# A change to a kernel

A Trainium2 kernel in raw Bass. Each change is traced through the code before it is run; then its result is given, and at the end why.

## The inputs

From the reference program:

~~~python
D_MODEL = 1024
BATCH = 1
SEQ = 1024
DEPTH = 1
CHUNK = 64
POOL_WIDTH = D_MODEL // 2
POOL_WINDOWS = (2, 4, 8, 16)
N_POOL_GROUPS = len(POOL_WINDOWS)
POOL_GROUP = POOL_WIDTH // N_POOL_GROUPS
ATTN_WIDTH = D_MODEL - POOL_WIDTH
HEAD_DIM = 64
N_HEADS = ATTN_WIDTH // HEAD_DIM
Q_BLOCK = 128
IN_WIDTH = POOL_WIDTH + 3 * ATTN_WIDTH + N_HEADS
N_EXPERTS = 32
TOP_K = 4
D_EXPERT = D_MODEL
SWIGLU_LIMIT = 7.0
SWIGLU_ALPHA = 1.702
EXPERT_BLOCK = 128
RMS_EPS = 1e-5
kernel_name = 'hybrid_pool_fox_moe_block'
_drawn_inputs = setup_inputs
def setup_inputs(seed: int = 0) -> dict:
    key = jax.random.key(seed)
    ks = jax.random.split(key, 16)
    f32 = jnp.float32
    L = DEPTH
    def nrm(k, shape, scale):
        return jax.random.normal(k, shape, f32) * scale
    return {
        'x': nrm(ks[0], (BATCH, SEQ, D_MODEL), 1.0),
        'g_mix': 1.0 + nrm(ks[1], (L, D_MODEL), 0.05),
        'w_in': nrm(ks[2], (L, D_MODEL, IN_WIDTH), D_MODEL ** -0.5),
        'b_forget': 2.0 + nrm(ks[3], (L, N_HEADS), 0.5),
        'w_pool': nrm(ks[4], (L, N_POOL_GROUPS, POOL_GROUP, POOL_GROUP), POOL_GROUP ** -0.5),
        'pool_scale': 1.0 + nrm(ks[5], (L, POOL_WIDTH), 0.1),
        'w_out': nrm(ks[6], (L, D_MODEL, D_MODEL), D_MODEL ** -0.5),
        'g_ffn': 1.0 + nrm(ks[7], (L, D_MODEL), 0.05),
        'w_router': nrm(ks[8], (L, D_MODEL, N_EXPERTS), D_MODEL ** -0.5),
        'b_router': nrm(ks[9], (L, N_EXPERTS), 0.01),
        'w_up': nrm(ks[10], (L, N_EXPERTS, D_MODEL, 2 * D_EXPERT), D_MODEL ** -0.5),
        'b_up': nrm(ks[11], (L, N_EXPERTS, 2 * D_EXPERT), 0.01),
        'w_down': nrm(ks[12], (L, N_EXPERTS, D_EXPERT, D_MODEL), D_EXPERT ** -0.5),
        'b_down': nrm(ks[13], (L, N_EXPERTS, D_MODEL), 0.01),
        'g_final': 1.0 + nrm(ks[14], (D_MODEL,), 0.05),
    }
def setup_inputs(seed=0):
    import zlib
    import numpy as np
    out = dict(_drawn_inputs(seed))
    spreads = {}
    factors = {'b_up': 8.0, 'b_down': 8.0}
    for name, (base, spread) in spreads.items():
        noise = np.random.default_rng([zlib.crc32(name.encode()), seed]).standard_normal(out[name].shape)
        drawn = base * np.exp(spread * noise) if base else spread * noise
        out[name] = __import__('jax').numpy.asarray(drawn.astype(out[name].dtype))
    for name, factor in factors.items():
        out[name] = (out[name] * factor).astype(out[name].dtype)
    return out
~~~

## The kernel

This version passes the check below. Parts that the changes do not touch are left out, as marked.

~~~python
from contextlib import ExitStack, nullcontext
import numpy as np
import concourse.bass as bass
from concourse import mybir
F32 = mybir.dt.float32
F32R = mybir.dt.float32r
BF16 = mybir.dt.bfloat16
I32 = mybir.dt.int32
U32 = mybir.dt.uint32
ALU = mybir.AluOpType
ACT = mybir.ActivationFunctionType
AX = mybir.AxisListType
P = 128
D = 1024
S = 1024
KT = D // P
NT = S // P
PW = 512
NG = 4
PAD = 16
AW = 512
HD = 64
NH = AW // HD
# ... lines 24 to 29 left out
CW = 512
# ... lines 31 to 33 left out
ITEMS = 64
# ... lines 35 to 38 left out
ROW = D + NE
class Map:
    def __init__(self, nc, at, end):
        self.nc, self.at, self.end = nc, at, end
    def take(self, name, shape, dt, at=None):
        size = 1
        for n in shape[1:]:
            size *= n
        size *= 2 if dt == BF16 else 4
        off = self.at if at is None else at
        if at is None:
            self.at += (size + 31) // 32 * 32
            assert self.at <= self.end, (name, self.at, self.end)
        return self.nc.alloc_sbuf_tensor_at(name, shape, dt, offset=off)
def build(nc, x, g_mix, w_in, b_forget, w_pool, pool_scale, w_out, g_ffn, w_router, b_router,
          w_up, b_up, w_down, b_down, g_final, ident_in, out):
    ctx = ExitStack()
    with ctx:
        def sem(name):
# ... lines 58 to 66 stand in the diff
        keep = Map(nc, (nc.sbuf_base + 31) // 32 * 32, nc.sbuf_usable_end)
        raw_at = keep.at
        raw = [keep.take(f"weights{i}", [P, KT, CW], F32) for i in range(NCH)]
        raw_r = [keep.take(f"weights{i}_r", [P, KT, CW], F32R, at=raw_at + 4 * KT * CW * i) for i in range(NCH)]
        yp_hi = keep.take("y_pool_hi", [P, 4, S], F32R, at=raw_at + 4 * KT * CW * 2)
        ya_hi = keep.take("y_attn_hi", [P, 4, S], F32R, at=raw_at + 4 * KT * CW * 3)
        h_rest = keep.take("h_t_rest", [P, KT, S], F32R, at=raw_at + 4 * KT * CW * 4)
# ... lines 74 to 77 left out
        top = keep.at
# ... lines 79 to 82 left out
        psum = [ps[:, i * 512:(i + 1) * 512] for i in range(8)]
# ... lines 84 to 86 left out
        def cols(w, c0, n=CW):
            return w[:, c0:c0 + n].rearrange("(k p) n -> p k n", p=P)
        def item_chunk(e, c):
            w, c0 = (w_up, (0, D, CW, D + CW)[c]) if c < 4 else (w_down, (c - 4) * CW)
            return w[0, bass.ds(e, 1), :, c0:c0 + CW].rearrange("e (k p) n -> p (e k) n", p=P)
        w_in0 = w_in[0]
        w_out0 = w_out[0]
# ... lines 94 to 101 stand in the diff
        m = phase()
        m.end = attn_end
        h_at = m.at
        hT = m.take("h_t", [P, KT, S], F32)
        hT_r = m.take("h_t_r", [P, KT, S], F32R, at=h_at)
        x_at = m.at
        xt = [m.take(f"xt{i}", [P, D], F32) for i in range(2)]
# ... lines 109 to 119 stand in the diff
        wf_rest = m.take("w_f_rest", [P, KT, NH], F32R)
        psc = m.take("pool_scale_col", [P, NG], F32)
        bfc = m.take("b_forget_col", [NH, 1], F32)
        rc = m.take("rcount", [P, PAD], F32)
        sqj = m.take("square_dump", [P, D], BF16)
        ssq = m.take("ssq", [P, NT], F32)
        rst = m.take("rstd", [P, 2 * NT], F32)
        N_V, N_U, N_Q, GRP = 0, NT, NT + 8, NT + 24
# ... lines 128 to 142 left out
        s_wf = sem("w_f_split")
        s_wi = [sem(f"w_in_landed{i}") for i in range(4)]
        s_wo = [sem(f"w_out_landed{i}") for i in range(2)]
        W_SLOT, REST_SLOT = (0, 1, 2, 1), (None, 3, 0, 3)
# ... lines 147 to 152 stand in the diff
        s_fx = sem("neg_log_f_done")
        s_nc = sem("neg_c_stored")
        s_rc = sem("rcount_set")
        s_uv = sem("pool_dve")
        s_pm = sem("pool_product")
        s_pe = sem("pool_evacuated")
        s_ps = [sem(f"pool_stored{i}") for i in range(2)]
        s_id = sem("identity_bf16")
        POOL_DONE = []
        count = 4
        for g in range(NG):
            count += (g + 1) + 3
# ... lines 165 to 170 stand in the diff
                if c >= 2:
                    act.wait_ge(s_g, 8 * (c - 1))
                for q in range(4):
                    act.activation(quarter(raw_r[REST_SLOT[c]], q), quarter(raw[W_SLOT[c]], q), ACT.Copy).then_inc(s_va, 1)
            def w_rest(dve, c):
                rest = raw_r[REST_SLOT[c]]
                for q in range(4):
                    dve.wait_ge(s_va, 4 * (c - 1) + q + 1)
                    dve.tensor_tensor(quarter(rest, q), quarter(raw[W_SLOT[c]], q), quarter(rest, q).bitcast(F32),
                                      ALU.subtract).then_inc(s_vb, 1)
            def w_round(act, c):
                for q in range(4):
                    act.wait_ge(s_vb, 4 * (c - 1) + q + 1)
                    act.activation(quarter(raw_r[W_SLOT[c]], q), quarter(raw[W_SLOT[c]], q), ACT.Copy).then_inc(s_vc, 1)
            def h_round_copy(act, i):
                act.wait_ge(s_g, i + 1)
                tok = slice(i * P, (i + 1) * P)
                act.activation(h_rest[:, :, tok], hT[:, :, tok], ACT.Copy).then_inc(s_ha, 1)
            def h_take_rest(dve, i):
                dve.wait_ge(s_ha, i + 1)
                tok = slice(i * P, (i + 1) * P)
                dve.tensor_tensor(h_rest[:, :, tok], hT[:, :, tok], h_rest[:, :, tok].bitcast(F32),
                                  ALU.subtract).then_inc(s_hb, 1)
            def h_round(act, i):
# ... lines 195 to 208 stand in the diff
                sp.dma_start(ident[:], ident_in).then_inc(s_c, 16)
                sp.dma_start(grow[:], g_mix.to_broadcast([P, D])).then_inc(s_c, 16)
                sp.dma_start(xt[1][:], x_rows[P:2 * P, :]).then_inc(s_x[1], 16)
                sp.dma_start(raw[0][:], pro_chunks[0]).then_inc(s_wi[0], 16)
                for i in range(2, NT):
# ... lines 214 to 220 stand in the diff
                sp.dma_start(bfc[:], b_forget.rearrange("o h -> h o"), allow_slow_non_contiguous=True).then_inc(s_c2, 16)
                sp.dma_start(psc[:], pool_scale[0].rearrange("(g p) -> p g", p=P),
# ... lines 223 to 234 stand in the diff
                pool.memset(one[:], 1.0).then_inc(s_eps, 1)
# ... lines 236 to 255 stand in the diff
                eng.wait_ge(s_g, n + 1)
                if N_U <= n < N_Q:
                    g, half = divmod(n - N_U, 2)
                    if g >= 2:
# ... lines 260 to 274 stand in the diff
                def squares(i):
                    act.wait_ge(s_x[i % 2], 16 * (i // 2 + 1))
                    if i >= 1:
# ... lines 278 to 280 left out
                    act.activation(rst[:, i:i + 1], ssq[:, i:i + 1], ACT.Sqrt, bias=epsb[:],
                                   scale=1.0 / D).then_inc(s_sq, 1)
                squares(0)
                for i in range(NT):
# ... lines 285 to 287 left out
                    act.activation(hT[:, 0:4, i * P:(i + 1) * P],
                                   psum[4][:].rearrange("p (k t) -> p k t", k=4), ACT.Copy).then_inc(s_he[0], 1)
                    if i % 2 == 1:
                        evac(act, i - 1)
# ... lines 292 to 302 left out
                act.activation(wf_r[:], wf[:], ACT.Copy).then_inc(s_wf, 1)
# ... lines 304 to 307 left out
                act.activation(identb[:], ident[:], ACT.Copy).then_inc(s_id, 1)
                act.wait_ge(s_fv, 3)
                act.activation(fln[:], fabs[:], ACT.Exp, scale=-1.0).then_inc(s_fa, 1)
                act.wait_ge(s_fa, 1)
                act.activation(fln[:], fln[:], ACT.Ln, bias=one[0:NH, :]).then_inc(s_fa, 1)
                def pool_out(g):
                    for half in range(2):
                        act.wait_ge(s_pm, 2 * g + half + 1)
                        if g >= 2 and half == 0:
# ... lines 317 to 333 stand in the diff
                def norm(i):
                    dve.wait_ge(s_sq, 2 * i + 2)
                    dve.reciprocal(rst[:, NT + i:NT + i + 1], rst[:, i:i + 1]).then_inc(s_rs, 1)
# ... lines 337 to 339 left out
                    dve.scalar_tensor_tensor(out=xn[i % 2][:], in0=xt[i % 2][:], scalar=rst[:, NT + i:NT + i + 1],
                                             in1=grow[:], op0=ALU.mult, op1=ALU.mult).then_inc(s_xn, 1)
                norm(0)
                for i in range(NT):
# ... lines 344 to 348 left out
                    if i % 2 == 0 and i >= 2:
                        evac(dve, i - 1)
# ... lines 351 to 356 left out
                dve.tensor_tensor(wf_rest[:], wf[:], wf_r[:].bitcast(F32), ALU.subtract).then_inc(s_wf, 1)
# ... lines 358 to 362 left out
                for half in range(2):
                    dve.wait_ge(s_f, half + 1)
                    dve.tensor_scalar(fz[:, half * 512:half * 512 + 512], psum[6 + half][0:NH, :], bfc[:], None,
                                      ALU.add).then_inc(s_fv, 1)
                dve.wait_ge(s_fv, 2)
                dve.scalar_tensor_tensor(out=fabs[:], in0=fz[:], scalar=-1.0, in1=fz[:],
                                         op0=ALU.mult, op1=ALU.max).then_inc(s_fv, 1)
                def forget_cumulate():
                    dve.wait_ge(s_fa, 2)
                    dve.scalar_tensor_tensor(out=fabs[:], in0=fz[:], scalar=0.0, in1=fln[:],
                                             op0=ALU.min, op1=ALU.subtract).then_inc(s_fv, 1)
                    dve.wait_ge(s_fv, 4)
                    dve.tensor_scalar(fln[:], fabs[:], -1.0, None, ALU.mult).then_inc(s_fx, 1)
                    dve.wait_ge(s_fx, 1)
                    dve.tensor_tensor_scan(negc[:], fln[:], fln[:], 0.0, ALU.add, ALU.max).then_inc(s_fv, 1)
                dve.wait_ge(s_rc, PAD)
                cnt = 4
                for g in range(NG):
                    evac(dve, N_U + 2 * g + 1)
                    u = ubuf[g % 2]
                    dve.wait_ge(s_ge[0], (N_U + 2 * g) // 2 + 1)
                    dve.wait_ge(s_ge[1], (N_U + 2 * g) // 2 + 1)
# ... lines 385 to 387 left out
                    for lev in range(g + 1):
                        dst = usum[lev % 2]
                        if lev >= 1:
                            dve.wait_ge(s_uv, cnt)
                        elif g >= 1:
                            dve.wait_ge(s_pm, 2 * g)
                        dve.tensor_tensor(dst[:, PAD:], src[:, PAD:], src[:, PAD - w:PAD + S - w],
                                          ALU.add).then_inc(s_uv, 1)
                        cnt += 1
                        src, w = dst, 2 * w
                    other = usum[(g + 1) % 2]
                    dve.wait_ge(s_uv, cnt)
                    dve.scalar_tensor_tensor(out=other[:, PAD:], in0=src[:, PAD:], scalar=1.0 / w,
                                             in1=u[:, PAD:], op0=ALU.mult, op1=ALU.subtract).then_inc(s_uv, 1)
                    cnt += 1
                    dve.wait_ge(s_uv, cnt)
                    dve.tensor_tensor(src[:, PAD:PAD + w - 1], src[:, PAD:PAD + w - 1], rc[:, 0:w - 1], ALU.mult).then_inc(s_uv, 1)
                    cnt += 1
                    dve.wait_ge(s_uv, cnt)
                    dve.tensor_tensor(other[:, PAD:PAD + w - 1], src[:, PAD:PAD + w - 1],
                                      u[:, PAD:PAD + w - 1], ALU.subtract).then_inc(s_uv, 1)
                    cnt += 1
# ... lines 410 to 426 stand in the diff
                    if i == 0:
                        pe.wait_ge(s_wi[0], 16)
                    pe.wait_ge(s_he[0], i + 1)
# ... lines 430 to 433 left out
                    last.then_inc(s_g, 1)
                def pool_product(g):
                    pe.wait_ge(s_uv, POOL_DONE[g])
                    if g == 0:
                        pe.wait_ge(s_fv, 2)
# ... lines 439 to 456 left out
                def split_product(o, w, w_rest, half):
                    tok = slice(half * 512, half * 512 + 512)
# ... lines 459 to 464 left out
                for half in range(2):
                    pe.wait_ge(s_hc, 4 * half + 4)
                    split_product(psum[6 + half][0:NH, :], lambda k: wf_r[:, k, :], lambda k: wf_rest[:, k, :],
                                  half).then_inc(s_f, 1)
                for n in range(N_U, GRP):
                    c, (t, half) = 1 + (n - N_U) // 8, divmod((n - N_U) % 8, 2)
# ... lines 471 to 473 left out
                    w, rest, f = raw_r[W_SLOT[c]], raw_r[REST_SLOT[c]], slice(t * P, (t + 1) * P)
                    split_product(psum[n % 4][:], lambda k: w[:, k, f], lambda k: rest[:, k, f], half).then_inc(s_g, 1)
                    if half == 1 and n >= N_U + 5 and (n - N_U - 5) // 2 < NG:
                        pool_product((n - N_U - 5) // 2)
        m = phase()
        m.end = attn_end
        ya_at = m.at
# ... lines 481 to 493 stand in the diff
        gfr = m.take("g_ffn_row", [P, D], F32)
        mix_end = m.at - 4 * (4 * S + D)
        s_mc = sem("mix_consts")
        s_oh = sem("out_proj_rounded")
        s_ol = sem("out_proj_rest_done")
        QT = 2 * NT
        ORDER = (7, 0, 6, 1, 5, 2, 4, 3)
# ... lines 501 to 507 stand in the diff
        s_rr = sem("row_sum_inv_done")
        s_Pn = [sem("prob_low_normed"), sem("prob_high_normed")]
        s_T = sem("prob_transposed")
        s_E = [sem("pt_even_done"), sem("pt_odd_done")]
        s_O = sem("attn_product")
# ... lines 513 to 522 left out
            first, tiles = 3 * (n // 2) + 2 * (n % 2), tile_of(n)[1] + 1
            return [(first + b, 4 * b, min(4, tiles - 4 * b)) for b in range(1 if n % 2 else 2)]
        def product_number(h2, g):
            return 4 * h2 + list(PRODUCT_AT.values()).index(g)
# ... lines 527 to 552 stand in the diff
                    for n in range(QT):
                        w = min(tile_of(n)[1] + 1, 4) * P
                        pool.wait_ge(s_rr, QT * j + n + 1)
                        pool.tensor_tensor(prob(n)[:, 0:w], prob(n)[:, 0:w], rrs[:, n:n + 1].to_broadcast([P, w]),
                                           ALU.mult).then_inc(s_Pn[0], 1)
            def evac_pt(eng, j, n, parity):
                h2, qi = tile_of(n)
                for tb, k0, blocks in banks(n):
# ... lines 561 to 568 stand in the diff
                    else:
                        eng.tensor_copy(dst, src).then_inc(s_E[1], 1)
            @block.scalar
            def _(act):
# ... lines 573 to 575 left out
                def exp(j, n):
                    w, c = (tile_of(n)[1] + 1) * P, n % QT
                    act.wait_ge(s_nm, QT * j + n + 1)
# ... lines 579 to 581 left out
                def y_out(j, h2, g):
                    o = product_number(h2, g)
                    act.wait_ge(s_O, NPROD * j + NPROD + o + 1)
                    r = HD * h2
                    act.activation(ya[r:r + HD, bass.ds(j, 1), g * 2 * P:(g + 1) * 2 * P],
                                   psum[7][0:HD, 0:2 * P].unsqueeze(1), ACT.Copy).then_inc(s_Oy, 1)
                exp(0, 0)
                with act.Fori(0, NH // 2) as j:
                    for n in range(QT):
# ... lines 591 to 602 left out
                    act.activation(yp_hi[:, bass.ds(j, 1), :], ypool[:, bass.ds(j, 1), :], ACT.Copy).then_inc(s_oh, 1)
                    for half in range(2):
                        act.wait_ge(s_wo[half], 16)
                        q = bass.ds(j * 2, 2)
                        act.activation(raw_r[half][:, q, :], raw[4 + half][:, q, :], ACT.Copy).then_inc(s_oh, 1)
            @block.vector
            def _(dve):
                dve.sem_inc(s_E[1], 1)
                def neg_max(j, n):
                    w, c = (tile_of(n)[1] + 1) * P, n % QT
                    dve.wait_ge(s_S, QT * j + n + 1)
                    dve.tensor_reduce(nmx[:, c:c + 1], logits_at(n)[:, 0:w], AX.X, ALU.max,
                                      negate=True).then_inc(s_nm, 1)
                def norm(j, n):
                    w, c = (tile_of(n)[1] + 1) * P, n % QT
                    dve.wait_ge(s_P, QT * j + n + 5)
                    dve.reciprocal(rrs[:, c:c + 1], rsm[:, c:c + 1]).then_inc(s_rr, 1)
                    if n % 2 == 0:
                        dve.wait_ge(s_rr, QT * j + n + 1)
                        dve.tensor_scalar(prob(n)[:, 512:w], prob(n)[:, 512:w], rrs[:, c:c + 1], None,
                                          ALU.mult).then_inc(s_Pn[1], 1)
# ... lines 624 to 626 left out
                with dve.Fori(0, NH // 2) as j:
                    for n in range(QT):
                        if n + 2 < QT:
                            norm(j, n + 1)
                            neg_max(j, n + 2)
                        elif n + 2 == QT:
                            norm(j, n + 1)
                            with dve.If(j + 1 < NH // 2):
                                neg_max(j, QT)
                        else:
                            with dve.If(j + 1 < NH // 2):
                                norm(j, QT)
                                neg_max(j, QT + 1)
                        evac_pt(dve, j, n, 1)
                    dve.wait_ge(s_oh, 3 * j + 1)
                    dve.tensor_tensor(yp_lo[:, bass.ds(j, 1), :], ypool[:, bass.ds(j, 1), :],
                                      yp_hi[:, bass.ds(j, 1), :].bitcast(F32), ALU.subtract).then_inc(s_ol, 1)
                    for half in range(2):
                        dve.wait_ge(s_oh, 3 * j + half + 2)
                        q = bass.ds(j * 2, 2)
                        dve.tensor_tensor(raw_r[4 + half][:, q, :], raw[4 + half][:, q, :], raw_r[half][:, q, :].bitcast(F32),
                                          ALU.subtract).then_inc(s_ol, 1)
            @block.tensor
# ... lines 650 to 666 stand in the diff
                        pe.wait_ge(s_E[tb % 2], TB // 2 * j + tb // 2 + 1)
                        if k0 == 0:
                            pe.wait_ge(s_Pn[0], QT * j + n + 1)
                        else:
                            pe.wait_ge(s_Pn[1], NT * j + n // 2 + 1)
                        for b in range(blocks):
                            last = pe.transpose(psum[5 + tb % 2][:, b * P:(b + 1) * P],
                                                prob(n)[:, (k0 + b) * P:(k0 + b + 1) * P], ident[:])
                        last.then_inc(s_T, 1)
                def product(j, h2, g):
                    last_step = NT * h2 + max(ORDER.index(2 * g), ORDER.index(2 * g + 1))
                    for e in range(2):
                        pe.wait_ge(s_E[e], TB // 2 * j + 1 + (banks_until(last_step) + 1 - e) // 2)
                    pe.wait_ge(s_Oy, NPROD * j + product_number(h2, g) + 1)
# ... lines 681 to 687 stand in the diff
                logits(0, 1)
                with pe.Fori(0, NH // 2) as j:
                    for n in range(QT):
                        if n + 2 < QT:
                            logits(j, n + 2)
                        else:
                            with pe.If(j + 1 < NH // 2):
                                logits(j, n + 2)
                        transposes(j, n)
                        for h2 in range(2):
                            if n - NT * h2 in PRODUCT_AT:
                                product(j, h2, PRODUCT_AT[n - NT * h2])
# ... lines 700 to 707 left out
        m2 = Map(nc, mix_end + 4 * (4 * S + D), late_at)
# ... lines 709 to 783 left out
        part = m.take("last_part", [NE, ITEMS], F32)
# ... lines 785 to 789 left out
        with nc.Block() as block:
# ... lines 791 to 803 left out
            def _(pool):
# ... lines 805 to 830 left out
                for i in range(NT):
# ... lines 832 to 834 left out
                    pool.dma_start(h2g_d[i * P:(i + 1) * P, 0:D], h2r[i % 4][:]).then_inc(s_hs[i % 4], 16)
                pool.wait_ge(s_gv, 4)
                pool.tensor_tensor(ohg[:], ohe[:], gat[:].unsqueeze(3).to_broadcast([P, NT, TOPK, NE]),
                                   ALU.mult).then_inc(s_go, 1)
                pool.wait_ge(s_gv, 5)
                pool.dma_start(h2g_d.rearrange("(i p) r -> p i r", p=P)[:, :, D:ROW], gall[:]).then_inc(s_gs, 16)
# ... lines 841 to 845 left out
            def _(act):
                def norm(i):
# ... lines 848 to 854 left out
                    act.activation(tiny[:, 4:5], tiny[:, 3:4], ACT.Sqrt, bias=epsb[:], scale=1.0 / D).then_inc(s_xs, 1)
                def h2_t(i):
                    for b in range(2):
                        act.wait_ge(s_tt, 2 * i + b + 1)
                        act.activation(h2t[:, 4 * b:4 * b + 4, :], psum[4 + b][:].rearrange("p (k t) -> p k t", k=4),
                                       ACT.Copy).then_inc(s_te, 1)
                def round_y(i):
                    tok = slice(i * P, (i + 1) * P)
                    act.activation(ya_hi[:, :, tok], ya[:, :, tok], ACT.Copy).then_inc(s_yh, 1)
# ... lines 864 to 877 left out
                act.activation(bdn_r[:], bdn[:], ACT.Copy).then_inc(s_bh, 1)
            @block.vector
            def _(dve):
# ... lines 881 to 885 left out
                def rest_y(i):
                    tok = slice(i * P, (i + 1) * P)
                    dve.wait_ge(s_yh, i + 1)
                    dve.tensor_tensor(ya_lo[:, :, tok], ya[:, :, tok], ya_hi[:, :, tok].bitcast(F32),
                                      ALU.subtract).then_inc(s_yl, 1)
# ... lines 891 to 897 left out
                def norm(i):
# ... lines 899 to 901 left out
                    dve.scalar_tensor_tensor(out=h2r[i % 4][:], in0=x2[i % 4][:], scalar=tiny[:, 5:6], in1=gfr[:],
                                             op0=ALU.mult, op1=ALU.mult).then_inc(s_h2, 1)
# ... lines 904 to 935 left out
                dve.tensor_tensor(ex[:], top8[:, :, 0:TOPK], top8[:, :, 0:1].to_broadcast([P, NT, TOPK]),
                                  ALU.subtract).then_inc(s_gl, 1)
# ... lines 938 to 955 left out
                dve.tensor_tensor(gat[:], ex[:], gsum[:, :, 1:2].to_broadcast([P, NT, TOPK]), ALU.mult).then_inc(s_gv, 2)
# ... lines 957 to 996 left out
            def _(pe):
                pe.wait_ge(s_mc, 32)
                def out_proj(i, half, between):
                    tok = slice(i * P, (i + 1) * P)
                    if i == 0:
                        pe.wait_ge(s_ol, 3 * NH // 2)
# ... lines 1003 to 1068 left out
        m.at, m.end = moe_at, late_at
        xg = m.take("xg", [P, KT, SLOTS], F32)
        rows = [m.take(f"xg_rows{b}", [P, ROW], F32) for b in range(2)]
# ... lines 1072 to 1089 left out
        BLK = (P, SLOTS - P)
# ... lines 1091 to 1118 left out
        with nc.Block() as block:
# ... lines 1120 to 1143 left out
            def _(pool):
                for b in range(2):
                    pool.memset(rows[b][:], 0.0).then_inc(s_z, 1)
# ... lines 1147 to 1174 left out
            def x_evac(eng, i, parity):
                for r in range(parity, 4, 2):
                    eng.wait_ge(s_xt, 4 * i + r + 1)
                    for b in range(2):
                        dst = xg[:, 2 * r:2 * r + 2, b * P:b * P + BLK[b]]
# ... lines 1180 to 1186 left out
            def _(act):
# ... lines 1188 to 1191 left out
                def round_copy(i, c):
                    act.wait_ge(s_raw[c], 16 * i + 16)
                    for q in range(4):
                        act.activation(quarter(wlo[c - 4], q), quarter(raw[c], q), ACT.Copy).then_inc(s_wa, 1)
                def round_chunk(i, c):
                    for q in range(4):
                        act.wait_ge(s_wb, 8 * i + 4 * (c - 4) + q + 1)
                        act.activation(quarter(raw_r[c], q), quarter(raw[c], q), ACT.Copy).then_inc(s_wc, 1)
                def round_hidden(i, part):
                    act.wait_ge(s_hf, 2 * i + part + 2)
                    act.activation(uh[:, 4 * part:4 * part + 4, :], hid[:, 4 * part:4 * part + 4, 0:P], ACT.Copy).then_inc(s_uh, 1)
                def sigmoids(i, w):
                    for part, c in enumerate(GLU):
                        act.wait_ge(s_evd, 4 * i + c + 1)
                        act.activation(sg[:, :, 0:w], gl[:, :, 0:w], ACT.Sigmoid, scale=ALPHA).then_inc(s_sg, 1)
# ... lines 1207 to 1217 left out
                def y_evac(i, w):
# ... lines 1219 to 1246 left out
                    for half in range(2):
                        for b in range(2):
# ... lines 1249 to 1252 left out
                            act.activation(yr[b][0:BLK[b], half * 512:(half + 1) * 512],
                                           psum[4 + 2 * half + b][0:BLK[b], :], ACT.Copy,
                                           scale=gc[0:BLK[b], b:b + 1]).then_inc(s_ye, 1)
# ... lines 1256 to 1264 left out
            def _(dve):
# ... lines 1266 to 1270 left out
                def position_col(i):
                    e = dve.value_load(tab[0:1, bass.ds(i, 1)], min_val=0, max_val=NE - 1)
                    dve.wait_ge(s_ip, i + 1)
                    dve.tensor_scalar(pcol[:].unsqueeze(2), posm[:, :, bass.ds(e, 1)], tbf[:, bass.ds(i, 1)], None,
                                      ALU.subtract).then_inc(s_pc, 1)
# ... lines 1276 to 1286 left out
                def x_in(i):
# ... lines 1288 to 1290 left out
                    for b in range(2):
                        dve.tensor_copy(gn[0:BLK[b], b:b + 1], rows[b][0:BLK[b], bass.ds(e + D, 1)]).then_inc(s_gn, 1)
                    x_evac(dve, i, 1)
                def weight_rest(i, c):
                    for q in range(4):
                        dve.wait_ge(s_wa, 8 * i + 4 * (c - 4) + q + 1)
                        dve.tensor_tensor(quarter(wlo[c - 4], q), quarter(raw[c], q), quarter(wlo[c - 4], q).bitcast(F32),
                                          ALU.subtract).then_inc(s_wb, 1)
                def hidden_rest(i, part):
                    dve.wait_ge(s_uh, 2 * i + part + 1)
                    h = slice(4 * part, 4 * part + 4)
                    dve.tensor_tensor(ul[:, h, :], hid[:, h, 0:P], uh[:, h, :].bitcast(F32), ALU.subtract).then_inc(s_ul, 1)
                def evac(i, w, c, e):
                    dve.wait_ge(s_pd, i * NCH + (c + 1))
                    part = c // 2
                    if c in GLU:
                        dve.wait_ge(s_hf, 2 * i + part + 1)
                        for t in range(4):
                            last = dve.tensor_scalar(gl[:, t, 0:w], psum[2 * (c % 2) + t // 2][:, (t % 2) * w:(t % 2 + 1) * w],
                                                     bup[:, 4 * part + t, bass.ds(e, 1)], LIMIT, ALU.add, ALU.min)
                        last.then_inc(s_evd, 1)
                        return
                    for t in range(4):
                        last = dve.tensor_scalar(ln_[:, t, 0:w], psum[2 * (c % 2) + t // 2][:, (t % 2) * w:(t % 2 + 1) * w],
                                                 bup[:, KT + 4 * part + t, bass.ds(e, 1)], LIMIT + 1.0, ALU.add, ALU.min)
                    last.then_inc(s_evd, 1)
                    dve.wait_ge(s_evd, 4 * i + c + 1)
                    dve.scalar_tensor_tensor(out=tm[:, :, 0:w], in0=ln_[:, :, 0:w], scalar=1.0 - LIMIT, in1=gl[:, :, 0:w],
                                             op0=ALU.max, op1=ALU.mult).then_inc(s_tm, 1)
                    dve.wait_ge(s_tm, 2 * i + part + 1)
                    dve.wait_ge(s_sg, 2 * i + part + 1)
                    dve.tensor_tensor(hid[:, 4 * part:4 * part + 4, 0:w], tm[:, :, 0:w], sg[:, :, 0:w],
                                      ALU.mult).then_inc(s_hf, 1)
# ... lines 1324 to 1327 left out
                def item(i, w):
# ... lines 1329 to 1332 left out
                    if w == P:
                        dve.tensor_copy(selx[:], pme[:, bass.ds(e, 1)].to_broadcast([P, P])).then_inc(s_bs, 1)
# ... lines 1335 to 1360 left out
            def _(pe):
# ... lines 1362 to 1395 left out
                def down(i, w, x_next):
# ... lines 1397 to 1403 left out
                    for part in range(2):
                        pe.wait_ge(s_hf, 2 * i + part + 2)
# ... lines 1406 to 1421 left out
                def split_down(i):
                    for part in range(2):
                        pe.wait_ge(s_ul, 2 * i + part + 1)
# ... lines 1425 to 1501 left out
        with nc.Block() as block:
            @block.sync
            def _(sp):
                for i in range(NT):
                    sp.dma_start(ac[i][:], acc_d[i * P:(i + 1) * P, :]).then_inc(s_fl[i], 16)
                    if i == 0:
                        sp.dma_start(gfin[:], g_final.unsqueeze(0).to_broadcast([P, D])).then_inc(s_gf, 16)
# ... lines 1509 to 1513 left out
            def _(act):
                for i in range(NT):
# ... lines 1516 to 1520 left out
                    act.activation(fs[:, NT + i:NT + i + 1], fs[:, i:i + 1], ACT.Sqrt, bias=epsb[:], scale=1.0 / D).then_inc(s_fa2, 1)
            @block.vector
            def _(dve):
                dve.wait_ge(s_gf, 16)
                for i in range(NT):
# ... lines 1526 to 1528 left out
                    dve.scalar_tensor_tensor(out=oo[i][:], in0=ac[i][:], scalar=fs[:, 2 * NT + i:2 * NT + i + 1],
                                             in1=gfin[:], op0=ALU.mult, op1=ALU.mult).then_inc(s_fo, 1)
# ... lines 1531 to 1545 left out
~~~

## The check

Each version is built for the chip and then run in the instruction-level simulator with its race detector on. The run must end, and the outputs must be finite and agree with the reference within bounds. A version can fail by a data race, a semaphore race, a deadlock, NaN or inf, wrong values, a read of memory that it has not written, or a refusal by the build. The simulator fills memory that was never written with NaN and refuses most reads of bytes that still belong to an earlier tile.

## Change 1, to the kernel above

~~~diff
--- before.py
+++ after.py
@@ -58,9 +58,9 @@
             return ctx.enter_context(nc.semaphore(name))
         x_rows = x.rearrange("b s d -> (b s) d")
         out_rows = out.rearrange("b s d -> (b s) d")
-        qk_d = nc.dram_tensor("qk_d", [2, AW, S], F32).ap()
+        qk_d = nc.dram_tensor("qk_d", [2, 2, AW, S], F32).ap()
         v_d = nc.dram_tensor("v_d", [S, AW], F32).ap()
-        negc_d = nc.dram_tensor("negc_d", [NH, S], F32).ap()
+        negc_d = nc.dram_tensor("negc_d", [NH, 2, S], F32).ap()
         yp_d = nc.dram_tensor("yp_d", [PW, S], F32).ap()
         h2g_d = nc.dram_tensor("h2g_d", [S, ROW], F32).ap()
         acc_d = nc.dram_tensor("acc_d", [S, D], F32).ap()
@@ -94,8 +94,11 @@
         pro_chunks = [cols(w_in0, PW + 2 * AW), cols(w_in0, 0), cols(w_in0, PW), cols(w_in0, PW + AW),
                       cols(w_out0, 0), cols(w_out0, CW)]
         m = Map(nc, end - 4 * 4 * S - 2 * P, end)
-        QC = [m.take(f"q_rows{i}", [P, S], F32) for i in range(2)]
-        KC = [m.take(f"k_rows{i}", [P, S], F32) for i in range(2)]
+        st_at = m.at
+        QS = [m.take(f"q_stack{i}", [P, S], F32) for i in range(2)]
+        KS = [m.take(f"k_stack{i}", [P, S], F32) for i in range(2)]
+        QS_r = [m.take(f"q_stack_r{i}", [P, S], F32R, at=st_at + 4 * S * i) for i in range(2)]
+        KS_r = [m.take(f"k_stack_r{i}", [P, S], F32R, at=st_at + 4 * S * (2 + i)) for i in range(2)]
         maskb = m.take("mask", [P, P], BF16)
         s_on = sem("attn_consts")
         attn_end = end - 4 * 4 * S - 2 * P
@@ -109,11 +112,25 @@
         xn = [m.take(f"xn{i}", [P, D], F32) for i in range(2)]
         fz, fabs, fln, negc = [m.take(f"forget_{s}", [NH, S], F32, at=x_at + 4 * D * i)
                                for i, s in enumerate(("z", "abs", "ln", "neg_c"))]
+        nch = m.take("neg_c_rounded", [NH, S], F32R, at=x_at)
+        ncl = m.take("neg_c_rest", [NH, S], F32R, at=x_at + 4 * D)
+        grow_at = m.at
         grow = m.take("g_mix_row", [P, D], F32)
+        u_at = m.at
         ubuf = [m.take(f"u{i}", [P, PAD + S], F32) for i in range(2)]
         usum = [m.take(f"u_sum{i}", [P, PAD + S], F32) for i in range(2)]
+        pout_at = m.at
         pout = [m.take(f"pool_out{i}", [P, S], F32) for i in range(2)]
+        stage_at = m.at
         stage = [m.take(f"stage{i}", [P, 512], F32) for i in range(4)]
+        stage_hi = [m.take(f"stage_rounded{i}", [P, 512], F32R, at=stage_at + 4 * 512 * i) for i in range(4)]
+        stage_lo = [m.take(f"stage_rest{i}", [P, 512], F32R, at=grow_at + 4 * 512 * i if i < 2 else None) for i in range(4)]
+        QK_ROWS = HD + 2
+        QA = [m.take(f"q_and_ones{i}", [P, S], F32, at=u_at + 4 * S * i) for i in range(2)]
+        KA = [m.take(f"k_rest_and_neg_c{i}", [P, S], F32, at=u_at + 4 * S * (2 + i)) for i in range(2)]
+        QA_r = [m.take(f"q_and_ones_r{i}", [P, S], F32R, at=u_at + 4 * S * i) for i in range(2)]
+        KA_r = [m.take(f"k_rest_and_neg_c_r{i}", [P, S], F32R, at=u_at + 4 * S * (2 + i)) for i in range(2)]
+        VH = [m.take(f"v_head{i}", [P, NT, HD], F32, at=pout_at + 4 * NT * HD * i) for i in range(2)]
         wp = m.take("w_pool_sb", [P, NG, P], F32)
         wf = m.take("w_f", [P, KT, NH], F32)
         wf_r = m.take("w_f_r", [P, KT, NH], F32R)
@@ -147,6 +164,11 @@
         s_g = sem("proj_group")
         s_ge = [sem("proj_even_evacuated"), sem("proj_odd_evacuated")]
         s_st = [sem(f"proj_stored{i}") for i in range(4)]
+        s_qh = sem("qk_rounded")
+        s_ql = sem("qk_rest_done")
+        s_nh = sem("neg_c_rounded_done")
+        s_nl = sem("neg_c_rest_done")
+        s_ld = [sem(f"head_landed{i}") for i in range(2)]
         s_f = sem("forget_logits")
         s_fv = sem("forget_dve")
         s_fa = sem("forget_act")
@@ -165,6 +187,16 @@
             POOL_DONE.append(count)
         def quarter(t, q):
             return t[:, 2 * q:2 * q + 2, :]
+        def load_head(sp, h, s):
+            q = bass.ds(h * HD, HD)
+            for part in range(2):
+                sp.dma_start(QS[s][part * HD:(part + 1) * HD], qk_d[0, part, q]).then_inc(s_ld[s], 16)
+            for part in range(2):
+                sp.dma_start(KS[s][part * HD:(part + 1) * HD], qk_d[1, 0, q]).then_inc(s_ld[s], 16)
+            sp.dma_start(QA[s][0:HD], qk_d[0, 0, q]).then_inc(s_ld[s], 16)
+            sp.dma_start(KA[s][0:HD], qk_d[1, 1, q]).then_inc(s_ld[s], 16)
+            sp.dma_start(KA[s][HD:QK_ROWS], negc_d[bass.ds(h, 1)].rearrange("h a s -> (h a) s")).then_inc(s_ld[s], 16)
+            sp.dma_start(VH[s][:], v_d[:, q].rearrange("(k p) d -> p k d", p=P)).then_inc(s_ld[s], 16)
         with nc.Block() as block:
             def w_round_copy(act, c):
                 act.wait_ge(s_wi[c], 16)
@@ -195,14 +227,20 @@
                 act.wait_ge(s_hb, i + 1)
                 tok = slice(i * P, (i + 1) * P)
                 act.activation(hT_r[:, :, tok], hT[:, :, tok], ACT.Copy).then_inc(s_hc, 1)
-            def store(sp, n, slot):
-                sp.wait_ge(s_ge[n % 2], n // 2 + 1)
+            def stored_before(slot):
+                k = slot // 4
+                return 16 * min(k, 2) + 32 * max(k - 2, 0)
+            def store(sp, n):
                 if n < N_U:
-                    dst = v_d[n * P:(n + 1) * P, :]
-                else:
-                    ft, half = divmod(n - N_Q, 2)
-                    dst = qk_d[ft // 4, (ft % 4) * P:(ft % 4 + 1) * P, half * 512:half * 512 + 512]
-                sp.dma_start(dst, stage[slot % 4][:]).then_inc(s_st[slot % 4], 16)
+                    sp.wait_ge(s_ge[n % 2], n // 2 + 1)
+                    sp.dma_start(v_d[n * P:(n + 1) * P, :], stage[n % 4][:]).then_inc(s_st[n % 4], 16)
+                    return
+                ft, half = divmod(n - N_Q, 2)
+                rows, cols = slice((ft % 4) * P, (ft % 4 + 1) * P), slice(half * 512, half * 512 + 512)
+                sp.wait_ge(s_qh, n - N_Q + 1)
+                sp.dma_start(qk_d[ft // 4, 0, rows, cols], stage_hi[n % 4][:].bitcast(F32)).then_inc(s_st[n % 4], 16)
+                sp.wait_ge(s_ql, n - N_Q + 1)
+                sp.dma_start(qk_d[ft // 4, 1, rows, cols], stage_lo[n % 4][:].bitcast(F32)).then_inc(s_st[n % 4], 16)
             @block.sync
             def _(sp):
                 sp.dma_start(xt[0][:], x_rows[0:P, :]).then_inc(s_x[0], 16)
@@ -214,7 +252,7 @@
                     sp.wait_ge(s_xn, i - 1)
                     sp.dma_start(xt[i % 2][:], x_rows[i * P:(i + 1) * P, :]).then_inc(s_x[i % 2], 16)
                     if i >= 3:
-                        store(sp, i - 3, i - 3)
+                        store(sp, i - 3)
                     if i == 3:
                         sp.dma_start(raw[1][:], pro_chunks[1]).then_inc(s_wi[1], 16)
                 sp.dma_start(wf[:], cols(w_in0, PW + 3 * AW, NH)).then_inc(s_c2, 16)
@@ -223,12 +261,20 @@
                              allow_slow_non_contiguous=True).then_inc(s_c2, 16)
                 sp.dma_start(wp[:], w_pool[0].rearrange("g c d -> c g d")).then_inc(s_c2, 16)
                 for n in range(NT - 3, NT):
-                    store(sp, n, n)
+                    store(sp, n)
                 sp.dma_start(raw[2][:], pro_chunks[2]).then_inc(s_wi[2], 16)
                 sp.wait_ge(s_g, N_Q)
                 sp.dma_start(raw[1][:], pro_chunks[3]).then_inc(s_wi[3], 16)
                 for n in range(N_Q, GRP):
-                    store(sp, n, n - 8)
+                    store(sp, n)
+                    if n == N_Q + 12:
+                        for slot in range(2):
+                            sp.wait_ge(s_st[slot], stored_before(N_Q + slot + 4))
+                        sp.wait_ge(s_on, 4)
+                        sp.wait_ge(s_ps[0], 16 * NG // 2)
+                        sp.wait_ge(s_nc, 32)
+                        load_head(sp, 0, 0)
+                        load_head(sp, 1, 1)
             @block.gpsimd
             def _(pool):
                 pool.memset(epsb[:], EPS).then_inc(s_eps, 1)
@@ -236,20 +282,16 @@
                 for t in range(PAD):
                     pool.memset(rc[:, t:t + 1], 1.0 / (t + 1)).then_inc(s_rc, 1)
                 pool.wait_ge(s_rc, PAD)
-                for s in range(2):
-                    pool.memset(KC[s][HD:P], 0.0).then_inc(s_on, 1)
-                    pool.wait_ge(s_on, 3 * s + 1)
-                    pool.memset(QC[s][HD:P], 0.0).then_inc(s_on, 1)
-                    pool.wait_ge(s_on, 3 * s + 2)
-                    pool.memset(QC[s][HD:HD + 1], 1.0).then_inc(s_on, 1)
-                    pool.wait_ge(s_on, 3 * s + 3)
                 pool.memset(maskb[:], 0.0).then_inc(s_on, 1)
-                pool.wait_ge(s_on, 7)
+                pool.wait_ge(s_on, 1)
                 pool.affine_select(out=maskb[:], in_=maskb[:], pattern=[[-1, P]], compare_op=ALU.is_ge,
                                    fill=NEG, base=0, channel_multiplier=1).then_inc(s_on, 1)
                 for g in range(NG):
                     pool.wait_ge(s_pe, 2 * g + 2)
                     pool.dma_start(yp_d[g * P:(g + 1) * P, :], pout[g % 2][:]).then_inc(s_ps[g % 2], 16)
+                for s in range(2):
+                    pool.wait_ge(s_on, 2 + s)
+                    pool.memset(QA[s][HD:QK_ROWS], 1.0).then_inc(s_on, 1)
                 pool.wait_ge(s_ps[0], 16 * NG // 2)
                 pool.wait_ge(s_ps[1], 16 * NG // 2)
             def evac(eng, n):
@@ -260,15 +302,23 @@
                         eng.wait_ge(s_uv, POOL_DONE[g - 2])
                     dst = ubuf[g % 2][:, PAD + half * 512:PAD + half * 512 + 512]
                 else:
-                    slot = n if n < N_U else n - 8
-                    if slot >= 4:
-                        eng.wait_ge(s_st[slot % 4], 16 * (slot // 4))
-                    dst = stage[slot % 4][:]
-                scale = HD ** -0.5 if N_Q <= n < N_Q + 8 else 1.0
+                    if n >= 4:
+                        eng.wait_ge(s_st[n % 4], stored_before(n))
+                    dst = stage[n % 4][:]
                 if n % 2 == 0:
-                    eng.activation(dst, psum[n % 4][:], ACT.Copy, scale=scale).then_inc(s_ge[0], 1)
+                    eng.activation(dst, psum[n % 4][:], ACT.Copy).then_inc(s_ge[0], 1)
                 else:
-                    eng.tensor_scalar(dst, psum[n % 4][:], scale, None, ALU.mult).then_inc(s_ge[1], 1)
+                    eng.tensor_copy(dst, psum[n % 4][:]).then_inc(s_ge[1], 1)
+            def qk_scale(n):
+                return HD ** -0.5 if n < N_Q + 8 else 1.0
+            def qk_round(act, n):
+                act.wait_ge(s_g, n + 1)
+                act.wait_ge(s_st[n % 4], stored_before(n - 8))
+                act.activation(stage_hi[n % 4][:], psum[n % 4][:], ACT.Copy, scale=qk_scale(n)).then_inc(s_qh, 1)
+            def qk_rest(dve, n):
+                dve.wait_ge(s_qh, n - N_Q + 1)
+                dve.scalar_tensor_tensor(out=stage_lo[n % 4][:], in0=psum[n % 4][:], scalar=qk_scale(n),
+                                         in1=stage_hi[n % 4][:].bitcast(F32), op0=ALU.mult, op1=ALU.subtract).then_inc(s_ql, 1)
             @block.scalar
             def _(act):
                 act.wait_ge(s_eps, 2)
@@ -317,17 +367,25 @@
                             act.wait_ge(s_ps[g % 2], 16 * (g // 2))
                         act.activation(pout[g % 2][:, half * 512:half * 512 + 512], psum[6 + half][:], ACT.Copy,
                                        scale=psc[:, g:g + 1]).then_inc(s_pe, 1)
-                for n in range(N_U, GRP, 2):
-                    evac(act, n)
+                for n in [*range(N_U, N_Q, 2), *range(N_Q, GRP)]:
+                    if n < N_Q:
+                        evac(act, n)
+                    else:
+                        qk_round(act, n)
+                    if n == N_Q + 8:
+                        act.wait_ge(s_fv, 5)
+                        act.activation(nch[:], negc[:], ACT.Copy).then_inc(s_nh, 1)
+                    if n == N_Q + 10:
+                        act.wait_ge(s_nl, 1)
+                        act.dma_start(negc_d[:, 0, :], nch[:].bitcast(F32)).then_inc(s_nc, 16)
+                        act.dma_start(negc_d[:, 1, :], ncl[:].bitcast(F32)).then_inc(s_nc, 16)
                     if n in (N_U + 2, N_Q + 4):
                         w_round_copy(act, 2 if n < N_Q else 3)
                     if n in (N_U + 4, N_Q + 6):
                         w_round(act, 2 if n < N_Q else 3)
-                    if n >= N_U + 4 and (n - N_U - 4) // 2 < NG:
+                    if n >= N_U + 4 and n % 2 == 0 and (n - N_U - 4) // 2 < NG:
                         pool_out((n - N_U - 4) // 2)
-                act.wait_ge(s_fv, 5)
-                act.dma_start(negc_d, negc[:]).then_inc(s_nc, 16)
-                act.wait_ge(s_nc, 16)
+                act.wait_ge(s_nc, 32)
             @block.vector
             def _(dve):
                 dve.wait_ge(s_c, 32)
@@ -410,17 +468,22 @@
                     assert cnt == POOL_DONE[g]
                     if g == 1:
                         w_rest(dve, 2)
-                for n in range(N_Q + 1, GRP, 2):
-                    evac(dve, n)
+                for n in range(N_Q, GRP):
+                    qk_rest(dve, n)
                     if n == N_Q + 3:
                         forget_cumulate()
                     if n == N_Q + 5:
                         w_rest(dve, 3)
+                    if n == N_Q + 8:
+                        dve.wait_ge(s_nh, 1)
+                        dve.tensor_tensor(ncl[:], negc[:], nch[:].bitcast(F32), ALU.subtract).then_inc(s_nl, 1)
             @block.tensor
             def _(pe):
                 pe.wait_ge(s_c, 32)
                 def bank_free(n):
-                    if n >= 4:
+                    if n >= N_Q + 4:
+                        pe.wait_ge(s_ql, n - 4 - N_Q + 1)
+                    elif n >= 4:
                         pe.wait_ge(s_ge[n % 2], (n - 4) // 2 + 1)
                 def v_group(i):
                     bank_free(i)
@@ -481,13 +544,16 @@
         ya = m.take("y_attn", [P, 4, S], F32)
         ya_lo = m.take("y_attn_lo", [P, 4, S], F32R, at=ya_at)
         mix_at = m.at
-        VH = [m.take(f"v_head{i}", [P, NT, HD], F32) for i in range(2)]
         prb = [m.take(f"prob_big{i}", [P, S], F32) for i in range(2)]
         prs = [m.take(f"prob_small{i}", [P, 512], F32) for i in range(2)]
-        pt = [[m.take(f"prob_t{h}{g}", [P, 2 * g + 2, 2 * P], F32) for g in range(4)] for h in range(2)]
+        pt = [m.take(f"prob_t{g}", [P, 2 * g + 2, 2 * P], F32) for g in range(4)]
+        assert m.at <= grow_at
+        m.at = u_at + 4 * S * 4
         nmx = m.take("neg_max", [P, 16], F32)
         rsm = m.take("row_sum", [P, 16], F32)
         rrs = m.take("row_sum_inv", [P, 16], F32)
+        assert m.at <= pout_at
+        m.at = pout_at + 4 * NT * HD * 2
         yp_at = m.at
         ypool = m.take("y_pool", [P, 4, S], F32)
         yp_lo = m.take("y_pool_lo", [P, 4, S], F32R, at=yp_at)
@@ -501,7 +567,6 @@
         TB = 3 * NT
         PRODUCT_AT = {4: 3, 5: 0, 8: 2, 9: 1}
         NPROD = 8
-        s_ld = [sem(f"head_landed{i}") for i in range(2)]
         s_S = sem("logits")
         s_nm = sem("neg_max_done")
         s_P = sem("exp_done")
@@ -527,26 +592,16 @@
         with nc.Block() as block:
             @block.sync
             def _(sp):
-                def load_head(h, s):
-                    q = bass.ds(h * HD, HD)
-                    sp.dma_start(QC[s][0:HD], qk_d[0, q]).then_inc(s_ld[s], 16)
-                    sp.dma_start(KC[s][0:HD], qk_d[1, q]).then_inc(s_ld[s], 16)
-                    sp.dma_start(KC[s][HD:HD + 1], negc_d[bass.ds(h, 1), :]).then_inc(s_ld[s], 16)
-                    sp.dma_start(VH[s][:], v_d[:, q].rearrange("(k p) d -> p k d", p=P)).then_inc(s_ld[s], 16)
-                for slot in range(2):
-                    sp.wait_ge(s_st[slot], 16 * 5)
-                load_head(0, 0)
-                load_head(1, 1)
+                for slot in range(4):
+                    sp.wait_ge(s_st[slot], stored_before(GRP - 8 + slot))
                 sp.dma_start(ypool[:], yp_d.rearrange("(g p) t -> p g t", p=P)).then_inc(s_mc, 16)
                 sp.dma_start(gfr[:], g_ffn.to_broadcast([P, D])).then_inc(s_mc, 16)
-                for slot in range(4):
-                    sp.wait_ge(s_st[slot], 16 * 6)
                 for half in range(2):
                     sp.dma_start(raw[4 + half][:], pro_chunks[4 + half]).then_inc(s_wo[half], 16)
                 with sp.Fori(0, NH // 2 - 1) as j:
                     for s in range(2):
                         sp.wait_ge(s_O, NPROD * j + NPROD + 4 * (s + 1))
-                        load_head(2 * j + 2 + s, s)
+                        load_head(sp, 2 * j + 2 + s, s)
             @block.gpsimd
             def _(pool):
                 with pool.Fori(0, NH // 2) as j:
@@ -561,8 +616,8 @@
                     if tb % 2 != parity:
                         continue
                     eng.wait_ge(s_T, TB * j + 6 + tb + 1)
-                    eng.wait_ge(s_O, NPROD * j + product_number(h2, qi // 2) + 1)
-                    dst = pt[h2][qi // 2][:, k0:k0 + blocks, (qi % 2) * P:(qi % 2 + 1) * P]
+                    eng.wait_ge(s_O, NPROD * j + product_number(h2, qi // 2) + 5)
+                    dst = pt[qi // 2][:, k0:k0 + blocks, (qi % 2) * P:(qi % 2 + 1) * P]
                     src = psum[5 + parity][:, 0:blocks * P].rearrange("p (k t) -> p k t", t=P)
                     if parity == 0:
                         eng.activation(dst, src, ACT.Copy).then_inc(s_E[0], 1)
@@ -650,17 +705,19 @@
             def _(pe):
                 pe.sem_inc(s_T, 6)
                 pe.sem_inc(s_O, NPROD)
-                pe.wait_ge(s_on, 8)
+                pe.wait_ge(s_on, 4)
                 def logits(j, n):
                     h2, qi = tile_of(n)
                     if n % NT == 0:
-                        pe.wait_ge(s_ld[h2], 64 * j + 64 * (n // QT + 1))
+                        pe.wait_ge(s_ld[h2], 128 * j + 128 * (n // QT + 1))
                     pe.wait_ge(s_P, QT * j + n + (3 if n % 2 else 1))
                     w, o = (qi + 1) * P, logits_at(n)
                     for c0 in range(0, w, 512):
                         c1 = min(c0 + 512, w)
-                        pe.matmul(o[:, c0:c1], QC[h2][:, qi * P:(qi + 1) * P], KC[h2][:, c0:c1],
-                                  start=True, stop=c1 < w)
+                        keys, q = slice(c0, max(c1, c0 + 256)), slice(qi * P, (qi + 1) * P)
+                        pe.matmul(o[:, keys], QS_r[h2][:, q], KS_r[h2][:, keys], start=True, stop=False)
+                        pe.matmul(o[:, keys], QA_r[h2][0:QK_ROWS, q], KA_r[h2][0:QK_ROWS, keys],
+                                  start=False, stop=c1 < w)
                     pe.matmul(o[:, w - P:w], identb[:], maskb[:], start=False, stop=True).then_inc(s_S, 1)
                 def transposes(j, n):
                     for tb, k0, blocks in banks(n):
@@ -681,7 +738,7 @@
                     last_k = 2 * g + 1
                     for k in range(last_k + 1):
                         c = P if k == last_k else 0
-                        last = pe.matmul(psum[7][0:HD, c:2 * P], VH[h2][:, k, :], pt[h2][g][:, k, c:2 * P],
+                        last = pe.matmul(psum[7][0:HD, c:2 * P], VH[h2][:, k, :], pt[g][:, k, c:2 * P],
                                          start=(k == 0), stop=(k == last_k))
                     last.then_inc(s_O, 1)
                 logits(0, 0)
~~~

### Trace

1. Hunks in order.
   - `qk_d` gains a hi/rest axis and `negc_d` becomes `[NH, 2, S]`.
   - QC/KC become `QS`/`KS` with F32R names on the same bytes.
   - New overlays: `nch`/`ncl` on the forget rows, `stage_lo` partly on `grow`, `QA`/`KA` on the u buffers, `VH` on `pout`.
   - New semaphores are `s_qh`, `s_ql`, `s_nh`, `s_nl`, and `s_ld` moves out.
   - `load_head` issues 8 DMAs. `store` and `stored_before` change, and heads 0 and 1 load in the first block.
   - Pool memsets shrink to the mask and the `QA` ones.
   - `qk_round` (ACT) and `qk_rest` (DVE) replace the evacuations for n>=16. `bank_free` changes.
   - The attention map has one `pt` per g. The evac threshold becomes +5, `s_ld` counts 128, and logits use F32R pairs over at least 256 keys.

2. Stage slots: does `stored_before` count right? Each slot gets two v stores (32) and four q/k pairs (32 each). n=16 waits `stored_before(8)`=32, n=20 waits 64, n=28 waits 128. The final wait is `stored_before(24)`=160, which is 32+128. The wait precedes the write to `stage_hi`, and `qk_rest` follows `s_qh`, so both stage halves are free. For v, n=4..7 wait 16. All counts agree.

3. PSUM banks 0-3. ACT reads bank n%4, then DVE reads it after `dve.wait_ge(s_qh, n - N_Q + 1)`, so no two readers meet. PE n=20 waits `s_ql`>=1, the rest of n=16. n=19 waits `s_ge[1]`>=8, which is `evac(15)`, the last odd one. `qk_rest` takes one PSUM input and one SBUF input, which is legal. The dtypes out are 4-byte in SBUF.

4. Deadlock in the first block? ACT at n=18 runs `pool_out(3)`, needing the product PE issues after n=19. That group needs only `evac(15)`, which DVE runs before any `qk_rest`. DVE's g=3 waits `s_pm`>=6, the product after n=17, which needs `s_ge[1]`>=7. At n=20 ACT makes the chunk 3 copy and DVE takes the rest after `qk_rest(21)`. ACT has issued `qk_round(21)` and `(22)` before `w_round`, and PE group 22 needs `s_ql`>=3. That chain moves.

5. Forget rows. ACT at n=24 waits `s_fv`>=5 and writes `nch` over `fz`. `fz` was last read by the operation that made `s_fv` 4. DVE writes `ncl` over `fabs`, whose last reader raised `s_fx`, awaited before the scan. ACT at n=26 waits `s_nl` and sends two DMAs, so 32 is the full count. ACT waits 32 before the block ends, so source bytes at `x_at` are not reused early.

6. First head loads, issued by SP after store 28. Heads 0 and 1 need q rows from n=16,17 and k rows from n=24,25, all in slots 0 and 1. The wait is `stored_before(20)`=128, covering three q/k pairs. Could store 28 help slot 0 reach 128 early? Its issue follows `s_qh`>=13, and ACT reached that only after `s_st[0]`>=128. Slot 1 has nothing later issued. The v stores in slots 2 and 3 were awaited at 32 by `qk_round(18)` and `(19)`, which SP follows through `s_qh`. `s_nc` 32 covers the forget rows.

7. Destination bytes. `QA`/`KA` take 16384 bytes of the 16640 of ubuf and usum. Is the last pool product finished? SP waits `s_on`>=4. Pool raises it to 4 only after `s_pe`>=8, so after ACT read product 3, so after PE's last usum read. The ones memset on partitions 64-65 sits behind the same wait, and no DMA overwrites those rows. Two `VH` of 2048 bytes are exactly `pout[0]`, whose last store (g=2) makes `s_ps[0]` 32, awaited. `stage_lo[0:2]` covers `grow`, read last by the norms, and PE's groups depend on `s_xn`-ordered data.

8. Map of attention, base B. `grow_at` is B+32768+8192+8192 = B+49152. The new map is 16384+8192+4096+20480 = 49152, so the first assert holds with equality. Small columns end at u_at+16384+192, below `pout_at` at u_at+16640. `ypool` starts at B+73984 and ends at B+90368, gfr ends at B+94464, which matches `mix_end` plus its constant. Old end: B+94400, so growth is 64 bytes. `ypool` covers `pout[1]`, `stage` and the new `stage_lo` tiles. SP waits 160 on all four slots first, and Pool waited `s_ps`.

9. First-block space. It grows 4096 bytes: 90368 after `stage_lo`, then 2048+768+32+32+64+2048+32+64 gives B+95456. That is 992 above the attention map, under the same `attn_end`. The fixed allocations and `end` are left out, so the total cannot be formed. It remains a small risk.

10. Head loads counted: QS 2, KS 2, QA 1, KA 2, VH 1 = 8, so 128 per head. PE waits `128 * j + 128 * (n // QT + 1)`: 128 at j=0, 256 for n=16. The next load on a slot starts only after that head's four products, after which no logits of that head remain.

11. Shared `pt`. Product 8j+pn reuses the tile of product 8j+pn-4. With the initial 8, its completion is 8j+pn+5, the new threshold. At j=0 head 0 needs 5..8, met by the start value; head 1 needs 9..12. Does it block? Evac n=8 (g=3) needs the product at n=4, n=9 (g=0) that at n=5, n=12 (g=2) that at n=8, n=13 (g=1) that at n=9. All are issued before those transposes. The ACT lines placing `y_out` and PE's tail products are left out; nothing printed makes a cycle.

12. Logits. QS times KS is (q_hi+q_rest)·k_hi. QA times KA adds q_hi·k_rest plus the rounded and rest rows of neg c. Only q_rest·k_rest drops out, which is tiny. Row 65 of both is written, so K=66 has no unwritten row. Keys at w=128 are 0:256, at w=640 are 512:768, inside one bank and inside S. Only `0:w` is read. The start flag clears the bank once, and both following matmuls accumulate.

13. Do the F32R names read rounded data? `QS_r` bytes arrive by DMA of values written as F32R, and 1.0 is exact. The dtypes agree between DRAM and tile, so no DMA casts. The Trainium skill does not say that a builder refuses such a name on DMA-filled bytes.

14. No fault follows from the printed lines. The riskiest access is the early load of `QA`/`KA` over the pool buffers, closed by `sp.wait_ge(s_on, 4)` behind Pool's wait on `s_pe`. The remaining doubt is first-block space and a builder rule on F32R operands. The forecast is that the version passes.

Verdict before the run: it passes the check (chance of passing: 80 in 100).

### Result

The version read memory that it had not written, or went out of bounds.

~~~text
RuntimeError: Attempt to read data for sbuf tensor q_stack_r0_72 (id: 29) accessed memory that's potentially conflicting with
  - q_stack0_68 (line 52, 
~~~

## Trying a fix

The message, cut after its first entry, says that a read of `q_stack_r0` met bytes belonging to `q_stack0`. `load_head` writes `QS[s]` by DMA, in two halves of 64 rows, yet the change makes `logits` read `QS_r[h2]`, a second tensor on the same bytes that no instruction writes. `KS_r`, `QA_r` and `KA_r` have the same slip, the ones rows included. Elsewhere, as with `hT_r`, an instruction first writes the F32R name in place. A repair can supply that write after all 8 DMAs and before PE reads. DVE can do it: heads 0 and 1 before its loop, slot 0 after step 13, slot 1 at the iteration's end.

~~~diff
--- before.py
+++ after.py
@@ -572,4 +572,5 @@
         s_P = sem("exp_done")
         s_rr = sem("row_sum_inv_done")
+        s_hr = [sem(f"head_rounded{i}") for i in range(2)]
         s_Pn = [sem("prob_low_normed"), sem("prob_high_normed")]
         s_T = sem("prob_transposed")
@@ -664,4 +665,11 @@
             def _(dve):
                 dve.sem_inc(s_E[1], 1)
+                def take_head(s, loads, ones_end):
+                    dve.wait_ge(s_ld[s], loads)
+                    for to, frm, r in ((QS_r, QS, P), (KS_r, KS, P), (QA_r, QA, ones_end), (KA_r, KA, QK_ROWS)):
+                        dve.tensor_copy(to[s][0:r], frm[s][0:r]).then_inc(s_hr[s], 1)
+                dve.wait_ge(s_on, 4)
+                for s in range(2):
+                    take_head(s, 128, QK_ROWS)
                 def neg_max(j, n):
                     w, c = (tile_of(n)[1] + 1) * P, n % QT
@@ -694,4 +702,7 @@
                                 neg_max(j, QT + 1)
                         evac_pt(dve, j, n, 1)
+                        if n == QT - 3:
+                            with dve.If(j + 1 < NH // 2):
+                                take_head(0, 128 * j + 256, HD)
                     dve.wait_ge(s_oh, 3 * j + 1)
                     dve.tensor_tensor(yp_lo[:, bass.ds(j, 1), :], ypool[:, bass.ds(j, 1), :],
@@ -702,4 +713,6 @@
                         dve.tensor_tensor(raw_r[4 + half][:, q, :], raw[4 + half][:, q, :], raw_r[half][:, q, :].bitcast(F32),
                                           ALU.subtract).then_inc(s_ol, 1)
+                    with dve.If(j + 1 < NH // 2):
+                        take_head(1, 128 * j + 256, HD)
             @block.tensor
             def _(pe):
@@ -710,5 +723,5 @@
                     h2, qi = tile_of(n)
                     if n % NT == 0:
-                        pe.wait_ge(s_ld[h2], 128 * j + 128 * (n // QT + 1))
+                        pe.wait_ge(s_hr[h2], 4 * j + 4 * (n // QT + 1))
                     pe.wait_ge(s_P, QT * j + n + (3 if n % 2 else 1))
                     w, o = (qi + 1) * P, logits_at(n)
~~~

Each head now gives four F32R writes, which PE awaits as 4, 8, 12 and 16; the values are already rounded, so they stay. The ones rows are copied once and keep the F32R name. Slot 0 needs the product at PE step 9 and serves logits at step 14. Slot 1 needs the tail products, whose left-out lines are a deadlock risk. One more risk is ownership of bytes by partition in `QA`; another is a fault that the first one hid. Chance of passing: 73 in 100.

The patched version passed the check.

The run confirms the ownership fault, and its end shows that slot 1's guess at left-out tail products made no deadlock. The DVE copies rewrite already rounded values, so the patch quiets the check rather than changing a result; no chip run was made. DVE now waits for each load, and PE waits for four copies per head.

## Why change 1 failed

The rule comes from the check's text: the simulator refuses most reads of bytes that another tensor last wrote, and sharing an address does not share ownership. Before the change the DMAs wrote `QC` and `KC`, and the matmuls read the same names.

The q/k and neg c values were stored from F32R outputs, and the ones are exact. By the code, only the checker objects; no chip run shows it.

The trace in hindsight. Step 13 went wrong. It asked "Do the F32R names read rounded data?" and answered by value: "`QS_r` bytes arrive by DMA of values written as F32R". It then considered only a builder rule, and did not ask which instruction writes under the name `QS_r`.

The printed kernel showed the pattern that this check accepts. `raw` and `raw_r` also overlay, but ACT writes `raw_r[W_SLOT[c]]` before PE reads it. Where only the type of a read changes, the code keeps the name, as in `h_rest[:, :, tok].bitcast(F32)`.

Step 12's "Row 65 of both is written" holds for `QA` and `KA`, not for the names that the matmul reads. Step 14 inherited the omission by ranking space and a builder rule as the remaining doubts. The load order of step 6 and the count of 128 per head in step 10 hold; the patched version keeps both and adds the missing writes between load and logits.

To carry over. When a change adds a second tensor name at an existing address to alter the dtype, look for a write under that exact name before its first read, and again after every later write through the other name, such as the next load of a loop. If every write goes through the other name, this simulator refuses most reads under the new name even when the bytes and the ordering are right.
